# A change to a kernel

A Trainium2 kernel in raw Bass. Each change is traced through the code before it is run; then its result is given, and at the end why.

## The inputs

From the reference program:

~~~python
D_MODEL = 1024
BATCH = 1
SEQ = 512
DEPTH = 2
HEAD_DIM = 64
NSA_HEADS = 8
NSA_KV_GROUPS = 2
NSA_HPG = NSA_HEADS // NSA_KV_GROUPS
NSA_WIDTH = NSA_HEADS * HEAD_DIM
KV_WIDTH = NSA_KV_GROUPS * HEAD_DIM
CMP_BLOCK = 32
CMP_STRIDE = 16
CMP_HIDDEN = 128
SEL_BLOCK = 64
SEL_TOPK = 16
WINDOW = 512
Q_BLOCK = 128
GM_GROUPS = 8
GM_CHUNK = 128
GM_WIDTH = GM_GROUPS * HEAD_DIM
N_BRANCH = 2
D_FF = 2816
ROPE_THETA = 10000.0
EPS = 1e-6
NEG = -1e30
FORCE = 1e4
IN_SIZES = [NSA_WIDTH, 6 * KV_WIDTH, 3 * NSA_HEADS, 2 * GM_WIDTH, D_MODEL, D_MODEL]
IN_WIDTH = sum(IN_SIZES)
IN_SPLITS = np.cumsum(IN_SIZES)[:-1].tolist()
GRID_W = 64
CTX_LEN = 256
N_MIXERS = 2
N_POOL_GROUPS = 4
POOL_WINDOWS = (2, 4, 8, 16)
POOL_GROUP_DIM = D_MODEL // N_POOL_GROUPS
HEAD_DIM_2 = 128
N_Q_HEADS = D_MODEL // HEAD_DIM_2
N_KV_HEADS = 2
Q_PER_KV = N_Q_HEADS // N_KV_HEADS
QKV_DIM = (N_Q_HEADS + 2 * N_KV_HEADS) * HEAD_DIM_2
D_FF_2 = 4 * D_MODEL
N_MOD = 6
N_POOL_LAYERS = (DEPTH + 1) // 2
def setup_inputs(seed=0):
    out = dict(first_inputs(seed))
    for name, value in second_inputs(seed + 1).items():
        if name != "x":
            out[name + "_2"] = value
    return out
def setup_inputs(seed=0):
    import zlib
    import numpy as np
    out = dict(_drawn_inputs(seed))
    spreads = {}
    factors = {'cmp_pe': 7.724,
     'gm_ln_g': 4.613,
     'gm_ln_b': 4.607,
     'gm_bs': 3.21,
     'b_ada_2': 2.676,
     'g_mix_pre_2': 3.464,
     'g_mix_post_2': 2.702,
     'g_mlp_post_2': 2.881,
     'g_q_2': 8.0,
     'g_k_2': 8.0}
    for name, (base, spread) in spreads.items():
        noise = np.random.default_rng([zlib.crc32(name.encode()), seed]).standard_normal(out[name].shape)
        drawn = base * np.exp(spread * noise) if base else spread * noise
        out[name] = __import__('jax').numpy.asarray(drawn.astype(out[name].dtype))
    for name, factor in factors.items():
        out[name] = (out[name] * factor).astype(out[name].dtype)
    return out
~~~

## The kernel

This version passes the check below. Parts that the changes do not touch are left out, as marked.

~~~python
from contextlib import ExitStack
import numpy as np
import concourse.bass as bass
from concourse import mybir
F32 = mybir.dt.float32
F32R = mybir.dt.float32r
BF16 = mybir.dt.bfloat16
ALU = mybir.AluOpType
ACT = mybir.ActivationFunctionType
AX = mybir.AxisListType.X
D = 1024
KT = 8
S = 512
# ... lines 14 to 18 left out
NR, NW, NA, NE, NF0 = 2, 4, 2, 15, 3
# ... lines 20 to 94 left out
    last, use, before = [-1] * (NR + 1), [], []
# ... lines 96 to 102 left out
    done, out, waited = 16, [], 0
# ... lines 104 to 145 left out
    def up(self, *event, by=1):
        assert event not in self.fresh, event
        self.fresh.add(event)
        self.n += by
        self.at[event] = self.n
        return self.handle, by
# ... lines 152 to 156 left out
    def to(self, *event):
        if COUNTING[0]:
            return self.handle, self.at.get(event, 1)
        return self.handle, self.at[event]
# ... lines 161 to 164 left out
    def wait_ge(self, handle, value):
        if value > self.seen.get(id(handle), 0):
            self.seen[id(handle)] = value
            self.q.wait_ge(handle, value)
class Tally:
    def then_inc(self, *_):
        return self
# ... lines 172 to 191 left out
def memory(nc, ctx):
    _, nv = vec_layout()
    names = [0]
    def sb(scope, name, shape, dt=F32, side="left"):
        names[0] += 1
        return scope.enter_context(nc.sbuf_tensor(f"{name}_{names[0]}", shape, dt, side=side))
    M = Space()
    M.h = sb(ctx, "h", [128, KT, S])
    sb(ctx, "pad", [128, 8], side="right")
    lat, con, key = Space(), Space(), Space()
    M.lat, M.con, M.key = lat, con, key
    nn = ExitStack()
    lat.nH = sb(nn, "nH", [128, KT, S], F32R, side="right")
    lat.nL = sb(nn, "nL", [128, KT, S], F32R, side="right")
    M.raw = [sb(ctx, f"raw{i}", [128, 2048]) for i in range(NR)]
    M.WH = [sb(ctx, f"WH{i}", [128, 2048], F32R) for i in range(NW)]
    M.WL = [sb(ctx, f"WL{i}", [128, 2048], F32R) for i in range(NW)]
    M.raw.append(sb(ctx, "araw", [128, 1024 * NA]))
    M.araw = [M.raw[NR][:, 1024 * i:1024 * i + 1024] for i in range(NA)]
    M.cB = [sb(ctx, f"cB{i}", [128, 1024]) for i in range(2)]
    M.vec = sb(ctx, "vec", [128, (nv + 15) // 16 * 16])
    M.mods = sb(ctx, "mods", [128, 38 * 8])
    M.der = sb(ctx, "der", [128, 192])
    M.ident = sb(ctx, "ident", [128, 128])
    M.ones = sb(ctx, "ones", [128, 128])
    M.epsc = sb(ctx, "epsc", [128, 16])
    lat.scr = [sb(ctx, f"scr{i}", [128, S]) for i in range(4)]
    M.dummy = sb(ctx, "dummy", [128, 16])
    M.negm = sb(ctx, "negm", [128, 128], BF16)
    M.idb = sb(ctx, "idb", [128, 128], BF16)
    M.cneg = sb(ctx, "cneg", [128, 128], BF16)
    M.rowok = sb(ctx, "rowok", [128, 8])
    M.half = sb(ctx, "half", [128, 8])
    M.ctab = sb(ctx, "ctab", [128, 2, 32])
    M.edge = sb(ctx, "edge", [128, 4, 16])
    M.msk = sb(ctx, "msk", [128, 128])
    lat.rs = sb(ctx, "rs", [128, 16])
    M.banks = [ctx.enter_context(nc.psum_tensor(f"ps{i}", [128, 512], F32)) for i in range(8)]
    with ExitStack() as early:
        M.rows = [sb(early, f"row{j}", [128, 1024], side="right") for j in range(NE)]
    with ExitStack() as ph:
        M.hH = sb(ph, "hH", [128, 2, 4, S], F32R, side="right")
        M.hL = sb(ph, "hL", [128, 2, 4, S], F32R, side="right")
    with ExitStack() as ph:
        M.yaH = sb(ph, "yaH", [128, 4, S], F32R)
        M.yaL = sb(ph, "yaL", [128, 4, S], F32R)
# ... lines 238 to 259 left out
        M.ybH = sb(ph, "ybH", [128, 4, S], F32R)
        M.ybL = sb(ph, "ybL", [128, 4, S], F32R)
# ... lines 262 to 268 left out
        M.mH = sb(ph, "mH", [128, 8, S], F32R)
        M.mL = sb(ph, "mL", [128, 8, S], F32R)
    cx = ExitStack()
    M.xc = sb(cx, "xc", [128, KT, C])
    with ExitStack() as bc:
        con.nH = sb(bc, "nHc", [128, KT, C], F32R)
        con.scr = [sb(bc, f"scrc{i}", [128, C + 16]) for i in range(4)]
# ... lines 276 to 280 left out
        M.hHc = sb(bc, "hHc", [128, 2, 4, C], F32R)
        M.hLc = sb(bc, "hLc", [128, 2, 4, C], F32R)
        M.mid = [sb(bc, f"mid{i}", [128, 2 * C]) for i in range(4)]
        M.fin = [sb(bc, f"fin{i}", [128, S]) for i in range(2)] + [M.cB[1][:, i * S:i * S + S] for i in range(2)]
# ... lines 285 to 292 left out
        M.ma = sb(ph, "ma", [128, KT, S])
# ... lines 294 to 302 left out
    M.Vtk = sb(kv, "Vtk", [128, 6, 256], side="right")
# ... lines 304 to 308 left out
    key.scr = [M.cB[1][:, i * C:i * C + C] for i in range(4)]
# ... lines 310 to 313 left out
        M.Q = sb(ph, "Q", [128, 8, S])
# ... lines 315 to 321 left out
        M.Pb = [sb(ph, f"Pb{i}", [128, T]) for i in range(4)]
        M.PTb = sb(ph, "PTb", [128, 3, 3, S])
        M.st2 = sb(ph, "st2", [128, 4, 8])
        M.rq = sb(ph, "rq", [128, 8, 8])
    kv.close()
    nn.close()
    lat.N, con.N, key.N = S, C, C
    lat.half = []
    for x in range(2):
        half = Space()
        half.N, half.cols, half.stat = S // 2, slice(x * S // 2, (x + 1) * S // 2), M.banks[6 + x]
        half.nH, half.nL, half.scr, half.rs, half.r0 = lat.nH, lat.nL, lat.scr, lat.rs, 8 * x
        lat.half.append(half)
    return M
def build(nc, A, out):
# ... lines 337 to 339 left out
    with ctx:
        M = memory(nc, ctx)
        lat, con, key = M.lat, M.con, M.key
# ... lines 343 to 359 left out
        a_cB, a_whi, a_sq, a_rt = sem("a_cB"), sem("a_whi"), sem("a_sq"), sem("a_rt")
        a_xhi, a_fn, a_hhi, a_ev = sem("a_xhi"), sem("a_fn"), sem("a_hhi"), sem("a_ev")
        a_rot, a_exp, a_yhi, a_gt = sem("a_rot"), sem("a_exp"), sem("a_yhi"), sem("a_gt")
        v_one, v_wlo, v_row, v_mod, v_gain = sem("v_one"), sem("v_wlo"), sem("v_row"), sem("v_mod"), sem("v_gain")
        v_ssum, v_rcp, v_dg, v_xr, v_xlo = sem("v_ssum"), sem("v_rcp"), sem("v_dg"), sem("v_xr"), sem("v_xlo")
# ... lines 365 to 369 left out
        banks = M.banks
        bank_of, emptied_by = {}, {}
        now = Space()
# ... lines 373 to 411 left out
        def V(name, i=0, n=8):
            return M.vec[:, VEC[name] + i:VEC[name] + i + n]
# ... lines 414 to 434 left out
        raw_use, raw_before, first_third, last_third = raw_buffers(slots)
        def slot_pe(pe, want):
# ... lines 437 to 439 left out
            pe.wait_ge(*a_whi.to(k))
            pe.wait_ge(*v_wlo.to(k))
            return k
        def split_act(act, upto):
            for k in range(now.split["act"], min(upto, len(slots))):
                n = size(k)
                act.wait_ge(*ld_raw[raw_use[k]].to(k))
                if k >= NW:
                    act.wait_ge(*mm.to("slot", k - NW))
                act.q.activation(M.WH[k % NW][:, 0:n], M.raw[raw_use[k]][:, 0:n], ACT.Copy).then_inc(*a_whi.up(k))
                now.split["act"] = k + 1
        def split_dve(dve, upto):
            for k in range(now.split["dve"], min(upto, len(slots))):
                n = size(k)
                now.split["dve"] = k + 1
                dve.wait_ge(*ld_raw[raw_use[k]].to(k))
                if k >= NW:
                    dve.wait_ge(*mm.to("slot", k - NW))
                dve.wait_ge(*a_whi.to(k))
                dve.q.tensor_tensor(M.WL[k % NW][:, 0:n], M.raw[raw_use[k]][:, 0:n], M.WH[k % NW][:, 0:n].bitcast(F32),
                                    ALU.subtract).then_inc(*v_wlo.up(k))
        def split_half_dve(dve, k, x):
            n = size(k) // 2
            cut = slice(n * x, n * x + n)
            assert k == now.split["dve"]
            now.split["dve"] += x
            dve.wait_ge(*ld_raw[raw_use[k]].to(k))
            dve.wait_ge(*mm.to("slot", k - NW))
            dve.wait_ge(*a_whi.to(k))
            dve.q.tensor_tensor(M.WL[k % NW][:, cut], M.raw[raw_use[k]][:, cut], M.WH[k % NW][:, cut].bitcast(F32),
                                ALU.subtract).then_inc(*(v_wlo.up(k) if x else v_wlo.up(k, "half")))
# ... lines 471 to 481 left out
        def rows_act(act, upto):
            for j in range(now.rows["act"], upto):
                if j == 26:
                    act.wait_ge(*ld_cB[1].to("ctx"))
                    act.q.activation(M.cB[1][:, :], M.cB[1][:, :], ACT.Silu).then_inc(*a_cB.up("ctx"))
                if j == 8 * 18:
                    act.wait_ge(*ld_cB[0].to("c2"))
                    act.q.activation(M.cB[0][:, :], M.cB[0][:, :], ACT.Silu).then_inc(*a_cB.up("c2"))
            now.rows["act"] = max(upto, now.rows["act"])
        halved = [None]
        def rows_dve(dve, upto):
            for j in range(now.rows["dve"], upto):
# ... lines 494 to 497 left out
                for q in kinds:
# ... lines 499 to 501 left out
                    dve.wait_ge(*a_cB.to(cond_of(j, q)))
                    if q == kinds[-1]:
                        if a2:
                            dve.wait_ge(*v_row.to(j, "half", 1))
                        dve.q.scalar_tensor_tensor(
                            out=w[:, :], in0=w[:, :], scalar=1.0, in1=M.cB[q][:, :], op0=ALU.mult, op1=ALU.mult,
                            accum_out=total).then_inc(*v_row.up(j))
                        dve.wait_ge(*v_row.to(j))
                    else:
                        if halved[0] is not None:
                            dve.wait_ge(*v_row.to(*halved[0]))
                        for x in range(2):
                            cut = slice(512 * x, 512 * x + 512)
                            dve.q.scalar_tensor_tensor(
                                out=banks[6 + x][:, :], in0=w[:, cut], scalar=1.0, in1=M.cB[q][:, cut], op0=ALU.mult,
                                op1=ALU.mult, accum_out=M.half[:, x:x + 1]).then_inc(*v_row.up(j, "half", x))
                        dve.wait_ge(*v_row.to(j, "half", 1))
                        dve.q.tensor_tensor(total, M.half[:, 0:1], M.half[:, 1:2], ALU.add).then_inc(*v_row.up(j, 0))
                        halved[0] = (j, 0)
                    if f == 7:
                        bias = V("ada_b", l_ * 72 + m_ * 8) if b_ == 1 else V("b_ada_2", l_ * 48 + m_ * 8)
                        dve.wait_ge(*(v_row.to(j) if q == kinds[-1] else v_row.to(j, 0)))
                        dve.q.tensor_tensor(M.mods[:, m:m + 8], M.mods[:, m:m + 8], bias,
                                            ALU.add).then_inc(*v_mod.up(b_, l_, m_, q))
# ... lines 526 to 546 left out
        def warm_up(pe, n, *name):
            if n:
                b, free = take(*name)
                pe.wait_ge(*free)
                for i in range(n):
                    t = pe.q.matmul(b[:, 0:128], M.ones[:, :], M.ones[:, :], start=True, stop=True)
                t.then_inc(*mm.up(*name))
                emptied_by[name] = mm
        def sums_pe(pe, g, p, warm):
# ... lines 556 to 570 left out
            pe.q.matmul(b[:, 0:N], M.ones[:, :], p.scr[3][:, 0:N], start=True, stop=True).then_inc(*mm.up(g, "rstd"))
# ... lines 572 to 592 left out
        def sums_dve(dve, g, p, busy, rows=(0, 0, 0, 0)):
# ... lines 594 to 619 left out
        def gain_dve(dve, g, gain, b_, l_, m_, q=0):
            dve.wait_ge(*v_mod.to(b_, l_, m_, q))
            dve.wait_ge(*v_mod.to(b_, l_, m_ + 1, q))
# ... lines 623 to 630 left out
        def norm_act(act, g, p, x, came, busy, shift, ahead=None):
# ... lines 632 to 636 left out
            for i in range(8):
                act.wait_ge(*v_xr.to(g, i))
                act.q.activation(p.nH[:, i, 0:p.N], p.scr[i % 2][:, 0:p.N], ACT.Identity, scale=G[:, i:i + 1],
                                 bias=shift[:, i:i + 1]).then_inc(*a_xhi.up(g, i))
                if i % 2:
                    yield
        def norm_dve(dve, g, p, x, came, busy, gain=None, rows=(0, 0, 0, 0)):
# ... lines 644 to 649 left out
            def low(i):
                dve.wait_ge(*a_xhi.to(g, i))
                dve.wait_ge(*p_aff.to(g, i))
                dve.q.tensor_tensor(p.nL[:, i, 0:N], p.scr[2 + i % 2][:, 0:N], p.nH[:, i, 0:N].bitcast(F32),
                                    ALU.subtract).then_inc(*v_xlo.up(g, i))
# ... lines 655 to 669 left out
        def norm_pool(pool, g, p, shift):
# ... lines 671 to 674 left out
            for i in range(8):
                pool.wait_ge(*v_xr.to(g, i))
                if i >= 2:
                    pool.wait_ge(*v_xlo.to(g, i - 2))
# ... lines 679 to 684 left out
        def keep_act(act, g, p, x, came, busy, shift=None, keep=None, clear=()):
# ... lines 686 to 694 left out
            for i in range(8):
                act.wait_ge(*v_xr.to(g, i))
                act.q.activation(keep(i), p.scr[i % 2][:, 0:p.N], ACT.Identity, scale=G[:, i:i + 1],
                                 bias=shift[:, i:i + 1]).then_inc(*a_xhi.up(g, i))
# ... lines 699 to 738 left out
        def half_high_act(act, g, p, i, G, shift):
            act.wait_ge(*v_xr.to(g, i))
            act.q.activation(p.nH[:, i, p.cols], p.scr[i % 2][:, p.cols], ACT.Identity, scale=G[:, i:i + 1],
                             bias=shift[:, i:i + 1]).then_inc(*a_xhi.up(g, i))
# ... lines 743 to 765 left out
        def half_low_dve(dve, g, p, i):
            dve.wait_ge(*a_xhi.to(g, i))
            dve.wait_ge(*p_aff.to(g, i))
            dve.q.tensor_tensor(p.nL[:, i, p.cols], p.scr[2 + i % 2][:, p.cols], p.nH[:, i, p.cols].bitcast(F32),
                                ALU.subtract).then_inc(*v_xlo.up(g, i))
# ... lines 771 to 833 left out
        def both_halves_pool(pool, g, shift, between):
            G = der(g)
            pool.wait_ge(*v_gain.to(g))
            for x, p in enumerate(lat.half):
# ... lines 838 to 840 left out
                for i in range(8):
                    pool.wait_ge(*v_xr.to(h, i))
                    if i >= 2:
                        pool.wait_ge(*v_xlo.to(h, i - 2))
# ... lines 845 to 848 left out
        def wide_halves_pe(pe, want, n, g, names):
# ... lines 850 to 857 left out
            for x, p in enumerate(lat.half):
                h = g + "AB"[x]
                for i in range(nk):
                    pe.wait_ge(*a_xhi.to(h, i))
                    pe.wait_ge(*v_xlo.to(h, i))
# ... lines 863 to 949 left out
        def ffn_act(act, g, p, nf, gated, hH, open_end=False, lead=0):
# ... lines 951 to 953 left out
            def first(ci, f):
# ... lines 955 to 958 left out
                act.q.activation(p.scr[n % 2][:, 0:N], bank(g, "a", ci, f)[:, 0:N],
                                 ACT.Silu if gated else ACT.Relu).then_inc(*empties(a_fn, g, "a", ci, f))
# ... lines 961 to 966 left out
            for ci, (f0, cn) in enumerate(chunks):
                for f in range(0, cn, 2):
# ... lines 969 to 971 left out
                    if gated:
                        first(ci, f)
                        first(ci, f + 1)
# ... lines 975 to 979 left out
                    else:
                        for i in range(2):
                            first(ci, f + i)
# ... lines 983 to 992 left out
        def ffn_dve(dve, g, p, nf, gated, hH, hL, sink, open_end=False, lead=0):
# ... lines 994 to 1010 left out
            def low(ci, f):
                dve.wait_ge(*a_hhi.to(g, ci, f))
                dve.wait_ge(*v_pr.to(g, "b", ci, f))
                dve.q.tensor_tensor(hL[:, ci % 2, f, :], p.scr[2 + f % 2][:, 0:N], hH[:, ci % 2, f, :].bitcast(F32),
                                    ALU.subtract).then_inc(*v_hlo.up(g, ci, f))
# ... lines 1016 to 1026 left out
            for ci, (f0, cn) in enumerate(chunks):
                for f in range(0, cn, 2):
# ... lines 1029 to 1036 left out
                    low(ci, f)
                    low(ci, f + 1)
# ... lines 1039 to 1073 left out
        def network_end_pe(g):
            k0, last = now.pe, last_chunk(NF)
            now.pe += 3
            def group(pe, x, o):
# ... lines 1078 to 1081 left out
                for n, (k, cb, ci, f) in enumerate(parts):
                    pe.wait_ge(*a_whi.to(k))
                    pe.wait_ge(*v_wlo.to(k))
                    pe.wait_ge(*a_hhi.to(g, ci, f))
                    pe.wait_ge(*v_hlo.to(g, ci, f))
                    hi, lo = view(M.WH, k)[:, f, 128 * cb:128 * cb + 128], view(M.WL, k)[:, f, 128 * cb:128 * cb + 128]
# ... lines 1088 to 1098 left out
        def output_end_pe(g):
            k0 = now.pe
            now.pe += 4
            def group(pe, x, o):
# ... lines 1103 to 1108 left out
                pe.wait_ge(*a_whi.to(k))
                pe.wait_ge(*v_wlo.to(k))
# ... lines 1111 to 1114 left out
            def four(pe):
# ... lines 1116 to 1120 left out
                for part in (range(6), range(6, 8)):
                    for o in range(4):
                        k = k0 + o // 2
                        pe.wait_ge(*a_whi.to(k))
                        pe.wait_ge(*v_wlo.to(k))
                        hi, lo, cc = view(M.WH, k), view(M.WL, k), slice(o % 2 * 128, o % 2 * 128 + 128)
# ... lines 1127 to 1152 left out
        def enter_dve(dve, l, j):
# ... lines 1154 to 1156 left out
            split_dve(dve, k0 + NW)
# ... lines 1158 to 1162 left out
            if j == 2:
                dve.wait_ge(*v_mod.to(1, l, 5, 0))
            both_halves_dve(dve, g, update, lambda: gain_dve(dve, g, V("norm_g", (l * 3 + j) * 8), 1, l, 3 * j),
                            output_ahead(k0) if j == 2 else network_ahead(k0))
        def enter_pool(pool, l, j, between=lambda: None):
            g = f"mix{l}" if j == 1 else f"ffn{l}{j // 2}"
            both_halves_pool(pool, g, mod(1, l, 3 * j), between)
# ... lines 1170 to 1178 stand in the diff
                                stop=True)
            t.then_inc(*mm.up(g, "sum"))
            ks = [slot_pe_later("ffn_w_in") for _ in range(3)]
            names = [(g, x, 0, f) for x, f in (("a", 0), ("a", 1), ("b", 0), ("b", 1), ("a", 2), ("a", 3))]
            to = []
            for name in names:
                b, free = take(*name)
                pe.wait_ge(*free)
                to.append(b)
            first_bank[:] = [to[4], to[5], to[4]]
            def rows(f):
                pe.wait_ge(*a_cB.to("first"))
                if f == 2:
                    pe.wait_ge(*v_mod.to(g, 0))
                for m in range(2):
# ... lines 1194 to 1207 stand in the diff
                xh, xl = lat.nH[:, i, :], lat.nL[:, i, :]
# ... lines 1209 to 1215 stand in the diff
                    t = pe.q.matmul(to[j][:, :], lo[:, i, cc], xh, start=False, stop=i == 7, skip_group_check=True)
                    if i == 7:
# ... lines 1218 to 1227 stand in the diff
            pe.wait_ge(*v_mod.to(g, 2))
            for i in range(3):
                part(i, (4, 5))
            for i in range(3, 8):
                part(i, range(6))
        def slot_pe_later(want):
            k = now.pe
            assert slots[k][0] == want, (slots[k], want)
            now.pe += 1
            return k
        def start_act(act):
            g, G, shift = "ffn00", der("ffn00"), mod(1, 0, 0)
            act.q.activation(M.dummy[:, 0:1], M.epsc[:, 0:1], ACT.Silu)
# ... lines 1241 to 1247 stand in the diff
                act.q.activation(squares_at(i), M.h[:, i, :], ACT.Square).then_inc(*a_sq.up(g, i))
            act.q.activation(M.dummy[:, 1:2], M.epsc[:, 0:1], ACT.Sqrt)
            now.dummy = 3
# ... lines 1251 to 1258 stand in the diff
                    act.wait_ge(*ld_cB[0].to("c"))
                    act.q.activation(M.cB[0][:, :], M.cB[0][:, :], ACT.Silu).then_inc(*a_cB.up("c"))
                act.wait_ge(*v_gain.to(g, i))
                act.wait_ge(*v_xr.to(g, i))
                if i >= 2:
                    act.wait_ge(*v_xlo.to(g, i - 2))
                act.q.activation(lat.scr[2 + i % 2][:, :], lat.scr[i % 2][:, :], ACT.Identity, scale=G[:, i:i + 1],
                                 bias=shift[:, i:i + 1]).then_inc(*a_ev.up(g, "aff", i))
                act.q.activation(lat.nH[:, i, :], lat.scr[i % 2][:, :], ACT.Identity, scale=G[:, i:i + 1],
                                 bias=shift[:, i:i + 1]).then_inc(*a_xhi.up(g, i))
                split_act(act, {2: 3, 5: 4}.get(i, 0))
        def start_row_dve(dve, j):
            dve.wait_ge(*ld_of(j))
            dve.wait_ge(*a_cB.to("c"))
            m = mod_col[(1, 0, j // 8, 0)] + j % 8
            w = row_tile(j)
            dve.q.scalar_tensor_tensor(out=w[:, :], in0=w[:, :], scalar=1.0, in1=M.cB[0][:, :], op0=ALU.mult,
                                       op1=ALU.mult, accum_out=M.mods[:, m:m + 1]).then_inc(*v_row.up(j))
        def start_gain_dve(dve, g, f):
            m = mod_col[(1, 0, 0, 0)]
            two = M.mods[:, m:m + 16].rearrange("p (a b) -> p a b", a=2)[:, :, f]
# ... lines 1280 to 1289 stand in the diff
        def start_dve(dve):
            g = "ffn00"
            ssum = lat.scr[2][:, :]
            for i in range(1, 8):
                dve.wait_ge(*a_sq.to(g, i))
                if i == 1:
                    dve.q.tensor_tensor(ssum, squares_at(0), squares_at(1), ALU.add).then_inc(*v_ssum.up(g, 1))
# ... lines 1297 to 1303 left out
            for j in range(4):
                t = dve.q.tensor_scalar(lat.scr[3][:, j * 128:j * 128 + 128], M.ident[:, :], lat.rs[:, 4 + j:5 + j], None,
# ... lines 1306 to 1308 left out
            def low(i):
                dve.wait_ge(*a_ev.to(g, "aff", i))
                dve.wait_ge(*a_xhi.to(g, i))
                dve.q.tensor_tensor(lat.nL[:, i, :], lat.scr[2 + i % 2][:, :], lat.nH[:, i, :].bitcast(F32), ALU.subtract
                                    ).then_inc(*v_xlo.up(g, i))
            def scaled(i):
                if i >= 2:
                    dve.wait_ge(*a_xhi.to(g, i - 2))
# ... lines 1317 to 1337 stand in the diff
                start_row_dve(dve, i)
                if i > 4:
                    low(i - 1)
                start_row_dve(dve, 8 + i)
                start_gain_dve(dve, g, i)
                scaled(i)
            low(7)
            now.rows["dve"] = 16
# ... lines 1346 to 1360 left out
        def network_dve(dve, l, j):
# ... lines 1362 to 1368 left out
            def sink(dve, ci, o):
                if ci == o == 0:
                    dve.wait_ge(*v_mod.to(1, l, 6 * j + 2, 0))
                    dve.q.tensor_scalar(half, mod(1, l, 6 * j + 2), 0.5, None, ALU.mult).then_inc(*v_gain.up(g, "half"))
# ... lines 1373 to 1388 left out
        HALVES = (slice(0, 64), slice(64, 128))
# ... lines 1390 to 1421 left out
        def turn_v_pe(pe, g, i):
# ... lines 1423 to 1425 left out
            for j in range(4):
                c = slice(j * 128, j * 128 + 128)
                t = pe.q.transpose(b[:, c], lat.scr[2][:, c], M.ident[:, :])
# ... lines 1429 to 1432 left out
        def turn_gates_pe(pe, g):
# ... lines 1434 to 1436 left out
            for j in range(4):
                t = pe.q.transpose(b[:, j * 32:j * 32 + 24], lat.scr[2][0:24, j * 128:j * 128 + 128], M.ident[0:24, 0:24])
# ... lines 1439 to 1445 left out
        def compressed_values_pe(pe, g):
            b = banks[7]
# ... lines 1448 to 1481 left out
        def scores1_pe(pe, g, n):
# ... lines 1483 to 1485 left out
            if br == 0:
# ... lines 1487 to 1494 left out
                pe.q.matmul(b[:, 0:256].rearrange("p (a h b) -> p a h b", a=4, h=2), M.idb[:, :],
                            four.unsqueeze(2).broadcast_to([128, 4, 2, 32]), start=False, stop=True,
# ... lines 1497 to 1511 left out
        def turn1_pe(pe, g, u):
# ... lines 1513 to 1515 left out
            if br == 0:
                pe.wait_ge(*v_st.to(g, "Pc", hh))
                for x in range(4):
                    t = pe.q.transpose(b[0:64, 128 * x:128 * x + 128], M.Pc[:, 2 * x:2 * x + 2, :], M.ident[:, :])
            else:
                pe.wait_ge(*p_scl.to(g, u))
                i = place_of[UNITS[u]] % NP
                for x in range(qt + 1):
                    c = slice(128 * x, 128 * x + 128)
                    t = pe.q.transpose(b[:, c], M.P[i][:, c], M.ident[:, :])
            t.then_inc(*mm.up(g, "t", u))
        def values1_pe(pe, g, n):
            ft, br, qt = PAIRS[n]
            to, grp = banks[6 + ft % 2], ft // 2
# ... lines 1530 to 1607 left out
        def exp1_act(act, g, u):
# ... lines 1609 to 1616 left out
            act.q.activation(M.P[i][:, 0:nk], bank(g, "s", u)[:, 0:nk], ACT.Exp, bias=M.st[:, i, 0:1],
                             accum_out=M.st[:, i, 1:2]).then_inc(*empties(a_exp, g, "s", u))
# ... lines 1619 to 1624 left out
        def out1_act(act, g, n):
# ... lines 1626 to 1632 left out
            act.q.activation(y[:, :], banks[6 + ft % 2][:, :], ACT.Copy).then_inc(*a_ev.up(g, "y", ft))
            act.wait_ge(*a_ev.to(g, "y", ft))
            act.q.activation(M.yaH[:, ft, :], y[:, :], ACT.Copy).then_inc(*a_yhi.up(g, ft))
        def attention1_dve(dve, g, l):
# ... lines 1637 to 1677 left out
            def compressed_values():
                dve.wait_ge(*mm.to(g, "vc"))
                dve.wait_ge(*v_zero.to(g, "vc"))
                for hf, half in enumerate(HALVES):
                    rows = slice(32 * hf, 32 * hf + 31)
# ... lines 1683 to 1704 left out
            for k in (now.split["dve"] - 2, now.split["dve"] - 1):
                dve.wait_ge(*a_whi.to(k))
                dve.wait_ge(*v_wlo.to(k))
# ... lines 1708 to 1744 left out
        def inverse1_dve(dve, g, u):
# ... lines 1746 to 1757 left out
            two = M.gate[:, :, :].rearrange("p a (h b) -> p a h b", b=3)[:, :, hh:hh + 2, 0]
            inv4 = inv.rearrange("p (a h) -> p a h", a=4)
            dve.q.tensor_tensor(inv4, inv4, two, ALU.mult).then_inc(*v_st.up(g, "gated", u))
# ... lines 1761 to 1841 left out
        def gmlp_act(act, g):
# ... lines 1843 to 1849 left out
            for x in range(4):
                s = M.bst[:, x, :]
                act.wait_ge(*v_ln.to(g, x, "mean"))
                act.q.activation(s[:, 8:9], s[:, 7:8], ACT.Sqrt, bias=M.epsc[:, 0:1]).then_inc(*a_rt.up(g, "ln", x))
# ... lines 1854 to 2052 left out
        def pool_mean_dve(dve, g, f, hp, sp, y, N, was):
# ... lines 2054 to 2057 left out
            dve.q.scalar_tensor_tensor(out=y, in0=sums[:, 8:N + 8], scalar=2.0 ** -(f // 2 + 1), in1=x, op0=ALU.mult,
                                       op1=ALU.subtract).then_inc(*v_pl.up(g, f, "mid"))
# ... lines 2060 to 2070 left out
        def pool_low_dve(dve, g, f, gH, gL, y):
            dve.wait_ge(*a_yhi.to(g, f))
            dve.q.tensor_tensor(gL[:, f % 4, :], y, gH[:, f % 4, :].bitcast(F32), ALU.subtract).then_inc(*v_ylo.up(g, f))
# ... lines 2074 to 2076 left out
        def pool_out_act(act, g, grp, hp, N):
            for o in (2 * grp, 2 * grp + 1):
                act.wait_ge(*mm.to(g, "y", o))
                act.q.activation(hp[:, o, 8:N + 8], bank(g, "y", o)[:, 0:N], ACT.Copy,
                                 scale=V("pool_scale_2", o, 1)).then_inc(*empties(a_ev, g, "y", o))
# ... lines 2082 to 2302 left out
        def turn_dve(dve, post, g, into, was, gate, gains, k0):
# ... lines 2304 to 2321 left out
            def low(x, i):
                half_low_dve(dve, g + "AB"[x], lat.half[x], i)
# ... lines 2324 to 2416 left out
        def context_on_pe(pe):
# ... lines 2418 to 2431 left out
            def first(ci, f):
# ... lines 2433 to 2470 left out
        def context_on_act(act):
            g = "ctxmlp"
            def first(ci, f):
# ... lines 2474 to 2494 left out
        def context_on_dve(dve):
            g = "ctxmlp"
            def hidden(ci, f):
# ... lines 2498 to 2505 left out
                dve.q.tensor_tensor(M.hLc[:, ci % 2, f:f + 2, :], y[:, :].rearrange("p (a b) -> p a b", a=2),
                                    M.hHc[:, ci % 2, f:f + 2, :].bitcast(F32), ALU.subtract).then_inc(*v_hlo.up(g, ci, f))
# ... lines 2508 to 2529 left out
        def context_pool(pool):
            pool.wait_ge(*mm.to("mix1", "O", 1, 7))
            pool.q.dma_start(M.xc[:, :, :], A["ctxT"]).then_inc(*ld_xc.landed())
# ... lines 2533 to 2546 left out
        def spread_pe(pe, g, diag):
# ... lines 2548 to 2551 left out
            pe.q.matmul(b[:, :], M.ones[:, :], diag[:, :], start=True, stop=True).then_inc(*mm.up(g, "rstd"))
# ... lines 2553 to 2587 left out
        def latents_act(act):
# ... lines 2589 to 2600 left out
            for s in range(LATENTS_STEPS):
# ... lines 2602 to 2615 left out
                if s in (7, 8):
                    act.wait_ge(*v_gain.to(POOL2, "both"))
                    act.wait_ge(*v_zero.to(POOL2))
                    for i in range(4 * s - 28, 4 * s - 24):
                        act.wait_ge(*v_xr.to(POOL2, i))
                        act.q.activation(M.hp[:, i, 8:S + 8], lat.scr[i % 4][:, :], ACT.Identity, scale=both[:, i:i + 1],
                                         bias=shift[:, i:i + 1]).then_inc(*a_xhi.up(POOL2, i))
# ... lines 2623 to 2634 left out
                if 30 <= s < 33:
                    act.wait_ge(*v_gain.to(MLP2))
                    for i in LAST[s - 30]:
                        act.wait_ge(*v_xr.to(MLP2, i))
                        act.q.activation(lat.nH[:, i, :], lat.scr[i % 2][:, :], ACT.Identity, scale=der(MLP2)[:, i:i + 1],
                                         bias=shift2[:, i:i + 1]).then_inc(*a_xhi.up(MLP2, i))
                yield
        def latents_dve(dve):
# ... lines 2643 to 2656 left out
            for s in range(LATENTS_STEPS):
# ... lines 2658 to 2663 left out
                if s == 5:
# ... lines 2665 to 2669 left out
                    dve.q.tensor_tensor(der(POOL2, "both"), der(POOL2), V("final_g"), ALU.mult).then_inc(*v_gain.up(POOL2, "both"))
                    dve.wait_ge(*v_mod.to(2, 0, 2, 0))
                    dve.q.tensor_tensor(G, V("g_mix_post_2"), mod(2, 0, 2), ALU.mult).then_inc(*v_gain.up(POST2))
# ... lines 2673 to 2737 left out
        def low2_dve(dve, i):
            dve.wait_ge(*a_xhi.to(MLP2, i))
            dve.wait_ge(*p_aff.to(MLP2, i))
            dve.q.tensor_tensor(lat.nL[:, i, :], lat.scr[2 + i % 2][:, :], lat.nH[:, i, :].bitcast(F32), ALU.subtract
                                ).then_inc(*v_xlo.up(MLP2, i))
# ... lines 2743 to 2754 left out
        def head_spread_pe(pe, p, name):
# ... lines 2756 to 2759 left out
            pe.q.matmul(b[:, 0:p.N], M.ones[:, :], p.sdg[u][:, 0:p.N], start=True, stop=True).then_inc(*mm.up(name, "rstd"))
# ... lines 2761 to 2774 left out
        def rise_act(act, name):
            n = HEADS.index(name) - 2
            u = n % 2
            act.wait_ge(*mm.to(name, "raw"))
            if n >= 2:
                act.wait_ge(*mm.to(HEADS[n], "sum"))
            act.q.activation(lat.ssq[u][:, :], bank(name, "raw")[:, :], ACT.Square).then_inc(*a_sq.up(name))
# ... lines 2782 to 2790 left out
        def root_act(act, name):
# ... lines 2792 to 2794 left out
            act.q.activation(lat.srs[:, n, 0:4], bank("hsum")[:, 4 * n:4 * n + 4], ACT.Sqrt,
                             bias=M.epsc[:, 0:1] if k else M.epsc[:, 2:3], scale=1.0 / 128 if k else 1.0).then_inc(*ev)
            if n == 9:
                a_rt.again(name, "sum")
        def turn_head_act(act, name):
# ... lines 2800 to 2806 left out
            t.then_inc(*empties(a_rot, name, "raw"))
# ... lines 2808 to 2813 left out
            dve.q.tensor_tensor(M.tmp2[n % 2][:, :], bank(name, "raw")[:, :], M.tg[:, 0 if n > 1 else 2, :], ALU.mult
                                ).then_inc(*v_hn.up(name, "cos"))
        def turn_head_dve(dve, name, dst):
            n, k = HEADS.index(name) - 2, name[0] == "k"
            tmp, rot = M.tmp2[n % 2][:, :], M.rot2[n % 2][:, :]
            dve.wait_ge(*a_rot.to(name, "raw"))
# ... lines 2820 to 2909 left out
        def tail_dve(dve):
# ... lines 2911 to 2926 left out
            dve.wait_ge(*v_row.to(8 * len(adas) - 1))
# ... lines 2928 to 3050 left out
        def attention2_act(act):
# ... lines 3052 to 3071 left out
            for u in range(U2 + 4):
                split_act(act, {10: k0 + 8, 14: k0 + 9}.get(u, 0))
                if u < U2:
                    i = u % 4
                    act.wait_ge(*v_st.to("s2", u))
                    for part in range(2):
                        act.q.activation(M.Pb[i][:, 384 * part:384 * part + 384], bank("s2", u, part)[:, 0:384], ACT.Exp,
                                         bias=M.st2[:, i, 2:3], scale=M.rq[:, UNITS2[u][0], UNITS2[u][1]:UNITS2[u][1] + 1],
                                         accum_out=M.st2[:, i, 3 + part:4 + part]
# ... lines 3081 to 3087 left out
        def out2_act(act, u):
# ... lines 3089 to 3095 left out
            act.q.activation(y[:, :], banks[6 + hh % 2][:, :], ACT.Copy).then_inc(*a_ev.up("y2", hh))
            act.wait_ge(*a_ev.to("y2", hh))
            act.q.activation(lat.nH[:, hh, :], y[:, :], ACT.Copy).then_inc(*a_yhi.up("y2", hh))
        def attention2_dve(dve):
# ... lines 3100 to 3117 left out
            for u in range(U2 + 5):
                split_dve(dve, {11: k0 + 8, 15: k0 + 9}.get(u, 0))
# ... lines 3120 to 3123 left out
                if u >= 5 and UNITS2[u - 5][1] == 3:
                    hh = UNITS2[u - 5][0]
                    dve.wait_ge(*a_yhi.to("y2", hh))
                    dve.q.tensor_tensor(lat.nL[:, hh, :], lat.scr[hh % 2][:, :], lat.nH[:, hh, :].bitcast(F32),
                                        ALU.subtract).then_inc(*v_ylo.up("y2", hh))
# ... lines 3129 to 3163 left out
        def merge_end_pe():
            k0 = now.pe
            now.pe += 4
            def part(pe, x, o, tiles, to):
                k, c, cc = k0 + o // 2, lat.half[x].cols, slice(o % 2 * 128, o % 2 * 128 + 128)
                pe.wait_ge(*a_whi.to(k))
                pe.wait_ge(*v_wlo.to(k))
                hi, lo = view(M.WH, k), view(M.WL, k)
# ... lines 3172 to 3216 left out
        def rest_dve(dve):
            k0 = now.dve
            now.dve += 4
            split_dve(dve, k0 + NW)
            def gains():
                post_gain_dve(dve, "wopost", V("g_mix_post_2", 8), mod(2, 1, 2), v_mod.to(2, 1, 2, 0))
                gain_dve(dve, "latmlp1", V("g_mlp_pre_2", 8), 2, 1, 3)
# ... lines 3224 to 3232 left out
        def pe_program(pe):
            pe.wait_ge(*v_one.to("ones"))
# ... lines 3235 to 3257 left out
        def dve_program(dve):
            dve.q.memset(M.ones[:, :], 1.0).then_inc(*v_one.up("ones"))
            dve.q.memset(M.epsc[:, 0:1], EPS)
            dve.q.memset(M.epsc[:, 2:3], 128 * EPS)
            dve.q.memset(M.epsc[:, 1:2], EPS * EPS).then_inc(*v_one.up("eps"))
# ... lines 3263 to 3272 left out
        def pool_program(pool):
            pool.q.dma_start(M.vec[:, 0:NV], A["vec"]).then_inc(*ld_vec.landed())
            pool.q.dma_start(M.ident[:, :], A["ident"]).then_inc(*ld_id.landed())
# ... lines 3276 to 3287 left out
        def sp_program(sp):
            def raw(k):
                n = size(k)
                if raw_before[k] >= 0:
                    sp.wait_ge(*a_whi.to(raw_before[k]))
                    sp.wait_ge(*v_wlo.to(raw_before[k]))
                if k == first_third:
                    sp.wait_ge(*v_row.to(row_plan[k] - 1))
                if k in late:
                    sp.wait_ge(*mm.to(f"mix{late[k]}", "v", 3, 2))
                src = A["wst"][offs[k]:offs[k] + 128 * n].rearrange("(p n) -> p n", p=128)
                b = raw_use[k]
                sp.q.dma_start(M.raw[b][:, 0:n], src).then_inc(*ld_raw[b].landed(k))
            def row(j):
                if j == 26:
                    sp.q.dma_start(M.cB[1][:, :], A["cbc"]).then_inc(*ld_cB[1].landed("ctx"))
                if j >= NE + NA:
                    sp.wait_ge(*v_row.to(j - NA))
                if j in (row_plan[first_third], row_plan[first_third] + 1):
                    sp.wait_ge(*a_whi.to(last_third))
                    sp.wait_ge(*v_wlo.to(last_third))
                ld = ld_row[j] if j < NE else ld_araw[j % NA]
                sp.q.dma_start(row_tile(j)[:, :], A["ast"][j]).then_inc(*ld.landed(j))
            for i in range(4):
                sp.q.dma_start(M.h[:, 2 * i:2 * i + 2, :], A["xT"][:, 2 * i:2 * i + 2, :]).then_inc(*ld_h[i].landed())
            for f in range(NF0):
                for m in range(2):
# ... lines 3315 to 3328 stand in the diff
            sp.q.dma_start(M.rowok[:, 0:4], A["rowok"]).then_inc(*ld_rowok.landed())
            sp.q.dma_start(M.ctab[:, :, :], A["crope"]).then_inc(*ld_ctab.landed())
            sp.q.dma_start(M.msk[:, :], A["msk"]).then_inc(*ld_msk.landed())
            sp.q.dma_start(M.edge[:, :, :], A["edge"]).then_inc(*ld_edge.landed())
            for k in range(NR + 1, NR + NW - 1):
                raw(k)
            row(16)
            row(17)
            loaded, changed = 18, False
            for k in range(len(slots)):
                if loaded == 8 * 18 + 1 and k and row_plan[k - 1] == 8 * 18 and not changed:
                    changed = True
                    sp.wait_ge(*v_row.to(8 * 18 - 1))
                    sp.q.dma_start(M.cB[0][:, :], A["cb2"]).then_inc(*ld_cB[0].landed("c2"))
                if k + NR + NW - 1 < len(slots):
                    raw(k + NR + NW - 1)
# ... lines 3345 to 3348 left out
            one, two = (p.cols for p in lat.half)
# ... lines 3350 to 3352 left out
            for i in range(1, 8, 2):
                sp.wait_ge(*v_h.to("latmlp1postB", i))
                sp.q.dma_start(out[:, i - 1:i + 1, two], M.h[:, i - 1:i + 1, two]).then_inc(*st_out[i].landed(1))
# ... lines 3356 to 3370 left out
def tables():
    f = np.float32
    c = {}
    c["ident"] = np.eye(128, dtype=f)
# ... lines 3375 to 3399 left out
    row = np.ones((128, 4), f)
# ... lines 3401 to 3407 left out
    c["edge"] = np.ascontiguousarray(np.broadcast_to(o[None], (128, 4, 16)))
    return c
_IN = {"ident": (128, 128), "rope1": (128, 4, S), "crope": (128, 2, 32), "rope2": (128, 2, S), "msk": (128, 128),
       "rowok": (128, 4), "edge": (128, 4, 16)}
def kernel(**inputs):
# ... lines 3413 to 3416 left out
    I = {k: np.asarray(v) for k, v in inputs.items()}
# ... lines 3418 to 3444 left out
    for n, a in (("cb", I["c"]), ("cb2", I["c_2"]), ("cbc", I["c_ctx_2"])):
        arrays[n] = np.ascontiguousarray(np.broadcast_to(a.reshape(1, D), (128, D)))
# ... lines 3447 to 3453 left out
    arrays["bsb"] = np.ascontiguousarray(np.broadcast_to(bs, (2, 4, 2, 64, 128)).reshape(2, 4, 128, 128).transpose(0, 2, 1, 3))
    ln = np.stack([I["gm_ln_g"], I["gm_ln_b"]], 1)[:, None]
    arrays["lnp"] = np.ascontiguousarray(np.broadcast_to(ln, (2, 128, 2, 512)))
# ... lines 3457 to 3465 left out
~~~

## The check

Each version is built for the chip and then run in the instruction-level simulator with its race detector on. The run must end, and the outputs must be finite and agree with the reference within bounds. A version can fail by a data race, a semaphore race, a deadlock, NaN or inf, wrong values, a read of memory that it has not written, or a refusal by the build. The simulator fills memory that was never written with NaN and refuses most reads of bytes that still belong to an earlier tile.

## Change 1, to the kernel above

~~~diff
--- before.py
+++ after.py
@@ -1170,9 +1170,10 @@
         def squares_at(i):
             return (lat.scr[0][:, :], lat.scr[1][:, :], lat.scr[3][:, :], M.cB[1][:, 0:S], M.cB[1][:, S:2 * S])[i % 5]
         first_bank = [None] * NF0
+        spread_c = M.xc[:, 0:4, :].rearrange("p a b -> p (a b)")
         def start_pe(pe):
             g = "ffn00"
-            warm_up(pe, 30, g, "warm0")
+            warm_up(pe, 38, g, "warm0")
             pe.wait_ge(*v_ssum.to(g, 7))
             for j in range(4):
                 t = pe.q.matmul(banks[6][:, j:j + 1], lat.scr[2][:, j * 128:j * 128 + 128], M.ones[:, 0:1], start=True,
@@ -1194,14 +1195,14 @@
                     pe.wait_ge(*ld_of(8 * m + f))
                     w = row_tile(8 * m + f)
                     for i in range(KT):
-                        t = pe.q.matmul(first_bank[f][:, m:m + 1], w[:, 128 * i:128 * i + 128], M.half[:, i:i + 1],
+                        cut = slice(128 * i, 128 * i + 128)
+                        t = pe.q.matmul(first_bank[f][:, 128 * m:128 * m + 128], spread_c[:, cut], w[:, cut],
                                         start=i == 0, stop=i == KT - 1)
                 t.then_inc(*mm.up(g, "row", f))
             rows(0)
             pe.wait_ge(*v_dg.to(g))
             pe.q.matmul(banks[7][:, :], M.ones[:, :], lat.scr[3][:, :], start=True, stop=True).then_inc(*mm.up(g, "rstd"))
             rows(1)
-            rows(2)
             def part(i, which):
                 pe.wait_ge(*a_xhi.to(g, i))
                 pe.wait_ge(*v_xlo.to(g, i))
@@ -1209,7 +1210,7 @@
                 for j in which:
                     k, cc = ks[j // 2], slice(j % 2 * 128, j % 2 * 128 + 128)
                     pe.wait_ge(*a_whi.to(k))
-                    pe.wait_ge(*v_wlo.to(k))
+                    pe.wait_ge(*(v_wlo.to(k, "half") if i < 4 else v_wlo.to(k)))
                     hi, lo = view(M.WH, k), view(M.WL, k)
                     pe.q.matmul(to[j][:, :], hi[:, i, cc], xh, start=i == 0, stop=False, skip_group_check=True)
                     pe.q.matmul(to[j][:, :], hi[:, i, cc], xl, start=False, stop=False, skip_group_check=True)
@@ -1218,10 +1219,11 @@
                         t.then_inc(*mm.up(*names[j]))
                         if j % 2:
                             mm.again("slot", k)
+            for i in range(6):
+                pe.q.matmul(banks[6][:, 128:256], M.ones[:, :], M.ones[:, :], start=True, stop=True)
             part(0, (0, 1))
             part(1, (0, 1))
-            for i in range(8):
-                pe.q.matmul(banks[6][:, 128:256], M.ones[:, :], M.ones[:, :], start=True, stop=True)
+            rows(2)
             part(0, (2, 3))
             part(1, (2, 3))
             part(2, range(4))
@@ -1241,7 +1243,8 @@
             for i in range(8):
                 if i == 4:
                     act.wait_ge(*ld_vec.to())
-                    act.q.activation(M.half[:, :], V("c"), ACT.Silu).then_inc(*a_cB.up("first"))
+                    act.q.activation(spread_c.rearrange("p (a b) -> p a b", a=KT),
+                                     V("c").unsqueeze(2).broadcast_to([128, KT, 128]), ACT.Silu).then_inc(*a_cB.up("first"))
                 act.wait_ge(*h_came(0, 0)(i))
                 if i >= 5:
                     act.wait_ge(*v_ssum.to(g, max(1, i - 5)))
@@ -1251,8 +1254,8 @@
             act.wait_ge(*mm.to(g, "sum"))
             act.q.activation(lat.rs[:, 0:4], banks[6][:, 0:4], ACT.Sqrt, bias=M.epsc[:, 0:1], scale=1.0 / D
                              ).then_inc(*a_rt.up(g, "sum"))
+            act.q.activation(M.dummy[:, 2:3], M.epsc[:, 0:1], ACT.Silu)
             split_act(act, 1)
-            act.q.activation(M.dummy[:, 2:3], M.epsc[:, 0:1], ACT.Silu)
             for i in range(8):
                 if i == 2:
                     split_act(act, 2)
@@ -1280,10 +1283,14 @@
             bias = V("ada_b", 0, 16).rearrange("p (a b) -> p a b", a=2)[:, :, f]
             if f < NF0:
                 dve.wait_ge(*mm.to(g, "row", f))
-                dve.q.tensor_tensor(two, first_bank[f][:, 0:2], bias, ALU.add).then_inc(*v_mod.up(g, f))
-            else:
-                dve.wait_ge(*v_row.to(8 + f))
-                dve.q.tensor_tensor(two, two, bias, ALU.add).then_inc(*v_mod.up(g, f))
+                if f == 2:
+                    dve.wait_ge(*v_xlo.to(g, 0))
+                for x in range(2):
+                    dve.q.scalar_tensor_tensor(out=lat.scr[2 + f % 2][:, 128 * x:128 * x + 128], scalar=1.0, in1=M.ident[:, :],
+                                               in0=first_bank[f][:, 128 * x:128 * x + 128], op0=ALU.mult, op1=ALU.mult,
+                                               accum_out=two[:, x:x + 1]).then_inc(*v_row.up(8 * x + f))
+            dve.wait_ge(*v_row.to(8 + f))
+            dve.q.tensor_tensor(two, two, bias, ALU.add).then_inc(*v_mod.up(g, f))
             dve.wait_ge(*v_mod.to(g, f))
             dve.q.scalar_tensor_tensor(out=der(g)[:, f:f + 1], in0=mod(1, 0, 1)[:, f:f + 1], scalar=1.0,
                                        in1=V("norm_g")[:, f:f + 1], op0=ALU.add, op1=ALU.mult).then_inc(*v_gain.up(g, f))
@@ -1317,21 +1324,31 @@
                 else:
                     dve.wait_ge(*mm.to(g, "rstd"))
                 dve.q.tensor_tensor(lat.scr[i % 2][:, :], M.h[:, i, :], banks[7][:, :], ALU.mult).then_inc(*v_xr.up(g, i))
-            for i in range(2):
-                start_gain_dve(dve, g, i)
-                scaled(i)
-            split_dve(dve, 1)
+            def low_half(k, x):
+                cut = slice(1024 * x, 1024 * x + 1024)
+                dve.wait_ge(*a_whi.to(k))
+                dve.q.tensor_tensor(M.WL[k][:, cut], M.raw[raw_use[k]][:, cut], M.WH[k][:, cut].bitcast(F32), ALU.subtract
+                                    ).then_inc(*(v_wlo.up(k) if x else v_wlo.up(k, "half")))
+                now.split["dve"] = k + x
+            scaled(0)
+            start_gain_dve(dve, g, 0)
+            scaled(1)
+            start_gain_dve(dve, g, 1)
+            low_half(0, 0)
             low(0)
+            low_half(0, 1)
+            low(1)
+            scaled(2)
+            for x in range(2):
+                low_half(1, x)
             start_gain_dve(dve, g, 2)
-            scaled(2)
-            low(1)
-            split_dve(dve, 2)
+            low(2)
             start_row_dve(dve, 3)
-            low(2)
+            low_half(2, 0)
             start_row_dve(dve, 11)
             start_gain_dve(dve, g, 3)
             scaled(3)
-            split_dve(dve, 3)
+            low_half(2, 1)
             for i in range(4, 8):
                 if i == 4:
                     low(3)
@@ -3315,14 +3332,14 @@
                     j, o = 8 * m + f, first_at[2 * f + m]
                     src = A["wst"][o:o + 128 * 1024].rearrange("(p n) -> p n", p=128)
                     sp.q.dma_start(row_tile(j)[:, :], src).then_inc(*ld_row[j].landed(j))
-                if f in (0, NF0 - 1):
-                    raw(f // 2)
+                if f < 2:
+                    raw(f)
             sp.q.dma_start(M.cB[0][:, :], A["cb"]).then_inc(*ld_cB[0].landed("c"))
             for f in range(NF0, 8):
+                if f == NF0:
+                    raw(NR)
                 row(f)
                 row(8 + f)
-                if f == NF0:
-                    raw(NR)
             sp.q.dma_start(M.negm[:, :], A["negm"]).then_inc(*ld_negm.landed())
             sp.q.dma_start(M.idb[:, :], A["idb"]).then_inc(*ld_idb.landed())
             sp.q.dma_start(M.cneg[:, :], A["cneg"]).then_inc(*ld_cneg.landed())
~~~

### Trace

1. Hunks in order.
 - `spread_c` is a 1024-column fp32 view of `M.xc[:, 0:4, :]`; the warm-up goes from 30 to 38 matmuls.
 - `rows` now writes 128 columns per `m` into `first_bank[f]`, with `spread_c` stationary and `w` moving; `rows(2)` moves after `part(1, (0, 1))`.
 - `part` waits on `v_wlo.to(k, "half")` for i < 4.
 - Six filler matmuls into bank 6 move before `part(0, (0, 1))`.
 - ACT writes `spread_c` instead of `M.half`; a dummy Silu moves up.
 - `start_gain_dve` takes a diagonal through `lat.scr[2 + f % 2]` and raises `v_row` 8x+f.
 - `start_dve` gets `low_half` and a new order.
 - SP issues raw(1) after the f=1 rows, and `raw(NR)` before row(3).

2. Arithmetic of the new product. Before, `w[:, cut]` was stationary and out[o, m] = sum over p of w[p,o]·c[p,i]. Now every stationary column is c[:, i], so out[q, o] holds that same sum on each partition q. Multiplying by `M.ident` and accumulating leaves out[p, p] in `two[:, x:x+1]`, the old value. The broadcast `V("c").unsqueeze(2)` gives [128, 8, 128], matching the view with a=8. One DVE input is PSUM and the other SBUF, which is allowed. Two times 128 columns fit in a 512-column bank.

3. Accumulation bits: m=1's `start` clears the bits of m=0's columns in the same bank. By the Trainium skill's PSUM page a start flag clears bits, not data, and m=0 has already stopped. Its values survive.

4. Where does `spread_c` lie? `M.xc` is the first left allocation in `cx`, at the persistent top; the rows grow from the right after nH and nL.
 - Left large tensors: h 16384, raw 16384, WH 32768, WL 32768, araw 8192, cB 8192, scr 8192, giving 122880 bytes.
 - Left small tensors: mods 1216, der 768, ident 512, ones 512, epsc 64, dummy 64, three bf16 tables 768, rowok 32, half 32, ctab 256, edge 256, msk 512, rs 64, giving 5056.
 - Right: pad 32, nH and nL 32768, 15 rows 61440, giving 94240.
 - The sum is 222176 plus `vec`; 4096 more makes 226272, against 229376 for 224 KiB.
 
 So `vec` may take at most 3104 bytes, or 776 columns, less any scratch or other reserve, before `spread_c` meets row 14. `vec_layout` is left out. The visible entries (ada_b 144, b_ada_2 96, norm_g 48 and a run of 8s and 16s) suggest roughly 400. The sum already exceeds 208 KiB without `spread_c`, so the passing build cannot be reserving the 16 KiB scratch. Overlap is unlikely, but not closed exactly.

5. Later tenants of that space include `M.yaH`, which ACT first writes in the layer-0 mixer, and the context load, which waits on `mm.to("mix1", "O", 1, 7)`; the PE reads `spread_c` long before either. The first write is followed by `a_cB.up("first")`, and `rows` waits on it before its first matmul. No reader of `M.half` as the condition remains in the printed start code; later it is written as an accumulator before being read.

6. Bank reuse. `first_bank` is [to[4], to[5], to[4]]. For f=2 the PE waits `v_mod.to(g, 0)`; that add waits `v_row.to(8)`, raised by the second diagonal read. Parts (4, 5) come after `v_mod.to(g, 2)`, which follows the reads of f=1 and f=2 on DVE. No PE write meets a DVE read in one bank.

7. Filler in bank 6: can it collide with ACT's Sqrt on `banks[6][:, 0:4]`? The PE has already waited `v_dg.to(g)`, for the diagonal built from `lat.rs`, which follows that Sqrt. The rstd matmul comes after that wait and the filler later still. Ordered.

8. Scratch dumps.
 - f=0 writes scr[2], once ssum; `scaled(0)` waited `mm.to(g, "rstd")`, after the sum matmuls.
 - f=1 writes scr[3], whose diagonal the rstd matmul has finished reading.
 - f=2 writes scr[2] after `dve.wait_ge(*v_xlo.to(g, 0))`, so low(0) has read it.
 - ACT's affine writes wait `v_gain.to(g, i)`, which follows the dumps through v_row and v_mod.

 All three are covered.

9. Counters. Events 0, 8, 1, 9, 2, 10 are new in `v_row`; printed DVE code raises 3 and 11 onward, then 16 onward, so the fresh assertion holds. `v_wlo` becomes half0=1, full0=2, half1=3, full1=4, half2=5, full2=6, all on DVE. `lo[:, i, cc]` has 256 columns per i, so i < 4 lies in columns 0..1023, exactly the first half. `now.split["dve"]` ends at 3, as before. The dropped `ld_raw` wait is inherited: ACT waited for the load before `a_whi.up(k)`.

10. Deadlock, beginning of the chain. `raw(NR)` (k=2) has two ordinary raw buffers before it; the exact lines of `raw_buffers` are left out. If it follows slot 0, SP holds row(3) until `v_wlo(0)`. Before `low_half(0, 1)`, DVE needs rows 0, 8, 1, 9, raw(0), rstd, and ACT trips 0 and 1. All those loads precede SP's wait.

11. Deadlock, middle. `start_gain_dve(2)` needs PE `rows(2)`, which now follows `part(1, (0, 1))`, needing `v_xlo(1)` and half0. DVE issues low(1) earlier, and ACT's trip 1 needs only gain(1) and xr(1). `low_half(1, x)` needs `a_whi(1)`, which ACT raises at the top of trip i=2, before waiting for gain(2). raw(1) and cB[0] are already issued. Trip 2 needs `scaled(2)`, gain(2) and `v_xlo(0)`; low(2) then proceeds. No cycle.

12. Deadlock, end. `start_row_dve(3)` needs row 3, which SP can now issue, and the Silu of cB[0], done at i=2. `low_half(2, 0)` needs `a_whi(2)`, from `split_act(act, 3)` after trip 2. Trip 3 needs gain(3), xr(3) and `v_xlo(1)`; low(3) opens the loop at i=4. Parts for (4, 5) need half2, then full2 from i=4. The chain drains through low(7).

13. Weighing. The riskiest access is the ACT write of `spread_c` into phase memory while the rows are live. The byte sum in step 4 leaves at most 3104 bytes for `vec`, less any scratch or other reserve, which likely closes it. All printed orderings have a covering wait, so a pass is forecast; the residual risk is a race with row 14.

Verdict before the run: it passes the check (chance of passing: 82 in 100).

### Result

The version passed the check. It also gave the right result on a Trainium2 chip.

## Why change 1 passed

A near version failed with a data race:

~~~text
RaceCondition: Single-core race (core 0)
WRITE(q_57) without proper synchronization with prior op WRITE(row10_48) that updates ld_row10 to 16, but this WRITE only waited on ld_row10 >= 0. The prior op is SDMA packets on HWDGE queue of SP (qSPDynamicHW) engines 0,1,2,3,4,5,6,7,8,9,10,11,12,13,14,15 (#11 on engine 0).
Prior Instruction I-33114 :  SP DMACopy out=[dt.float32@row10_48_set:[[1024, 128], [1, 1024]]] in=[dt.float32@in_wst_set+77463552:[[1024, 128], [1, 1024]]] queue=qSPDynamicHW mode=Copy oob_is_err=True cce_op=AluOpType.bypass single_packet=False ant_dge_precooked=True  update:S[ld_row10]+=16
[cut]
~~~

From that version to this one:

~~~diff
--- before.py
+++ after.py
@@ -1171,5 +1171,5 @@
             return (lat.scr[0][:, :], lat.scr[1][:, :], lat.scr[3][:, :], M.cB[1][:, 0:S], M.cB[1][:, S:2 * S])[i % 5]
         first_bank = [None] * NF0
-        spread_c = M.q[:, 0:2, :].rearrange("p a b -> p (a b)")
+        spread_c = M.xc[:, 0:4, :].rearrange("p a b -> p (a b)")
         def start_pe(pe):
             g = "ffn00"
@@ -1284,6 +1284,8 @@
             if f < NF0:
                 dve.wait_ge(*mm.to(g, "row", f))
+                if f == 2:
+                    dve.wait_ge(*v_xlo.to(g, 0))
                 for x in range(2):
-                    dve.q.scalar_tensor_tensor(out=M.q[:, 2, 128 * x:128 * x + 128], scalar=1.0, in1=M.ident[:, :],
+                    dve.q.scalar_tensor_tensor(out=lat.scr[2 + f % 2][:, 128 * x:128 * x + 128], scalar=1.0, in1=M.ident[:, :],
                                                in0=first_bank[f][:, 128 * x:128 * x + 128], op0=ALU.mult, op1=ALU.mult,
                                                accum_out=two[:, x:x + 1]).then_inc(*v_row.up(8 * x + f))
~~~

The easiest place to break is the broadcast condition, written by ACT while the start rows are arriving. Its write waits on `ld_vec` and the events printed before it, not on any row load. So its bytes must lie clear of the start rows' tiles, or waits must order its write with their loads.

`spread_c = M.xc[:, 0:4, :]` gives it 4096 bytes at the bottom of the `cx` allocations, above the persistent left tensors and below row 14. The diagonal dump goes to `lat.scr[2 + f % 2]`, a persistent tensor. `dve.wait_ge(*v_xlo.to(g, 0))` guards its second use of scr[2].

The near version put both in `M.q`. Its message reports a write to `q_57` that waited on `ld_row10 >= 0`, against the SP load of `row10_48`, so `M.q` shared bytes with row 10. Likely the writer was the ACT broadcast or an early dump (f = 0 or 1). The dump for f = 2 follows PE's wait on row 10. The message does not name the instruction or its engine, and the placement of `M.q` is not printed.

The deciding rule comes from the code and the message: tensors of different scopes may share SBUF bytes, so a borrowed one needs free bytes or waits that order its accesses with the live owner's load and reads.

The trace in hindsight. The forecast was right. Step 4 decided it: 122880 + 5056 + 94240 = 222176, plus 4096 is 226272, leaving at most 3104 bytes (776 columns) for `vec` under 229376, less any scratch or other reserve. Its figure of "roughly 400" columns rested on a left-out layout; the clean run settles that no overlap raced. Step 8 correctly closed the dump.

Step 10 is false in "ACT trips 0 and 1": `low(0)` precedes `low_half(0, 1)` and `low(1)` follows it, so only trip 0 is needed there. The no-deadlock finding stands. Step 10's buffer use rested on the left-out `raw_buffers`; the run settles only that no deadlock followed. Step 7 relied partly on left-out lines between the Sqrt and the diagonal.

To carry over. When a start-up value is moved into a tensor borrowed from another scope, add up where its bytes lie against every tile live then, and check that waits order its accesses with the loads it could meet and with those tiles' readers.
